# A change to a kernel

A Trainium2 kernel in Tile for eight cores. Each change is traced through the code before it is run; then its result is given, and at the end why.

## The inputs

From the reference program:

~~~python
D_MODEL = 1024
BATCH = 1
SEQ = 256
DEPTH = 1
DEC_BATCH = 1
DEC_SEQ = 512
PAST_LEN = 128
GRID_W = 64
D_MIX = D_MODEL
D_ATTN = D_MIX // 2
D_CONV = D_MIX - D_ATTN
HEAD_DIM = 64
N_HEADS = D_ATTN // HEAD_DIM
NA_ROWS_MAX = 8
NA_COLS = 16
CONV_WIDTH = 31
N_GROUPS = 4
EXPERTS_PER_GROUP = 8
N_EXPERTS = N_GROUPS * EXPERTS_PER_GROUP
TOP_K = 2
D_EXPERT = D_MODEL // 2
MOE_BLOCK = 128
EPS = 1e-6
D_IN = 3 * D_ATTN + 2 * D_CONV
kernel_name = 'hymba_natten_conformer_hmoe_encoder'
_drawn_inputs = setup_float32
def setup_float32(seed: int = 0) -> dict:
    key = jax.random.key(0)
    ks = jax.random.split(key, 24)
    f32 = jnp.float32
    nrm = lambda k, s, sc: jax.random.normal(k, s, f32) * sc
    return {
        'x_prompt': nrm(ks[0], (BATCH, SEQ, D_MODEL), 1.0),
        'x_sample': nrm(ks[1], (DEC_BATCH, DEC_SEQ, D_MODEL), 1.0),
        'norm1_g': 1.0 + nrm(ks[2], (DEPTH, D_MODEL), 0.02),
        'w_in': nrm(ks[3], (DEPTH, D_MODEL, D_IN), D_MODEL ** -0.5),
        'rpb': nrm(ks[4], (DEPTH, N_HEADS, 2 * NA_ROWS_MAX - 1, 2 * NA_COLS - 1), 0.1),
        'attn_out_g': 1.0 + nrm(ks[5], (DEPTH, D_ATTN), 0.02),
        'conv_w': nrm(ks[6], (DEPTH, CONV_WIDTH, D_CONV), CONV_WIDTH ** -0.5),
        'conv_b': nrm(ks[7], (DEPTH, D_CONV), 0.02),
        'conv_ln_g': 1.0 + nrm(ks[8], (DEPTH, D_CONV), 0.02),
        'conv_ln_b': nrm(ks[9], (DEPTH, D_CONV), 0.02),
        'conv_out_g': 1.0 + nrm(ks[10], (DEPTH, D_CONV), 0.02),
        'w_out': nrm(ks[11], (DEPTH, D_MIX, D_MODEL), D_MIX ** -0.5),
        'norm2_g': 1.0 + nrm(ks[12], (DEPTH, D_MODEL), 0.02),
        'w_group': nrm(ks[13], (DEPTH, D_MODEL, N_GROUPS), D_MODEL ** -0.5),
        'b_group': nrm(ks[14], (DEPTH, N_GROUPS), 0.01),
        'w_expert': nrm(ks[15], (DEPTH, N_GROUPS, D_MODEL, EXPERTS_PER_GROUP), D_MODEL ** -0.5),
        'b_expert': nrm(ks[16], (DEPTH, N_GROUPS, EXPERTS_PER_GROUP), 0.01),
        'w_e_gate': nrm(ks[17], (DEPTH, N_EXPERTS, D_MODEL, D_EXPERT), D_MODEL ** -0.5),
        'w_e_up': nrm(ks[18], (DEPTH, N_EXPERTS, D_MODEL, D_EXPERT), D_MODEL ** -0.5),
        'w_e_down': nrm(ks[19], (DEPTH, N_EXPERTS, D_EXPERT, D_MODEL), D_EXPERT ** -0.5),
        'final_g': 1.0 + nrm(ks[20], (D_MODEL,), 0.02),
    }
def setup_float32(seed=0):
    import zlib
    import numpy as np
    out = dict(_drawn_inputs(seed))
    spreads = {}
    factors = {'conv_ln_g': 2.76,
     'conv_out_g': 2.671,
     'b_group': 15.766,
     'b_expert': 15.764,
     'final_g': 8.711,
     'attn_out_g': 4.898,
     'conv_ln_b': 5.516,
     'norm2_g': 3.916}
    for name, (base, spread) in spreads.items():
        noise = np.random.default_rng([zlib.crc32(name.encode()), seed]).standard_normal(out[name].shape)
        drawn = base * np.exp(spread * noise) if base else spread * noise
        out[name] = __import__('jax').numpy.asarray(drawn.astype(out[name].dtype))
    for name, factor in factors.items():
        out[name] = (out[name] * factor).astype(out[name].dtype)
    return out
def setup_inputs():
    return {k: jnp.asarray(v).astype(jnp.bfloat16) for k, v in setup_float32(0).items()}
~~~

## The kernel

This version passes the check below. Parts that the changes do not touch are left out, as marked.

~~~python
from contextlib import ExitStack
import numpy as np
import concourse.bass as bass
import concourse.tile as tile
from concourse import mybir
from concourse.replica_groups import PhysicalAddress, get_dma_mask_from_physical, logical_to_physical_core_id
F32 = mybir.dt.float32
F16 = mybir.dt.float16
BF = mybir.dt.bfloat16
I32 = mybir.dt.int32
U32 = mybir.dt.uint32
ALU = mybir.AluOpType
AF = mybir.ActivationFunctionType
AX = mybir.AxisListType
GROUPS = [list(range(8))]
EPS = 1e-6
NEG = -60000.0
CAP = 128
BIG = 1024.0
def input_shard_spec():
    c8 = ("core_a", "core_b", "hbm")
    return {
        "rpb": (None, c8, None, None),
        "conv_w": (None, None, c8),
        "conv_b": (None, c8),
    }
def _consts():
# ... lines 28 to 32 left out
    pp[127 - ((i // 8) % 4 * 32 + i // 32 * 8 + i % 8), i] = 1.0
    masks = []
    for t in (0, 1, 3):
        col = 16 * t + 15 - (i % 16)
        cs = np.clip(col - 8, 0, 48)[:, None]
        key = (16 * t - 8 + np.arange(32))[None, :]
        masks.append(np.where((key >= cs) & (key < cs + 16), 0.0, NEG))
    for t in range(2):
        col = 32 * t + 31 - (i % 32)
        cs = np.clip(col - 8, 0, 48)[:, None]
        key = (32 * t - 8 + np.arange(48))[None, :]
        masks.append(np.where((key >= cs) & (key < cs + 16), 0.0, NEG))
    iota = np.broadcast_to(1.0 + i[None, :], (128, 128))
    tok = ((i // 16) * 96 + i % 16)[:, None] + 16 * np.arange(6)[None, :]
    parts = [
        ("ident", eye), ("idst", np.tile(np.eye(64), (2, 1))), ("perm_s", ps), ("perm_p", pp),
        ("ms0", masks[0]), ("ms1", masks[1]), ("ms2", masks[2]), ("mp0", masks[3]), ("mp1", masks[4]),
        ("iota", iota), ("tri", (i[:, None] <= i[None, :]).astype(float)), ("ones", np.ones((128, 128))),
        ("tok", tok - BIG), ("blk", np.tile(np.eye(16), (8, 1))), ("ord", np.broadcast_to(3.0 - np.arange(4), (128, 4))),
# ... lines 52 to 57 left out
def kernel(tc, ins, outs):
    nc = tc.nc
    V, S, T, G, Y = nc.vector, nc.scalar, nc.tensor, nc.gpsimd, nc.sync
    x_s, x_p = ins["x_sample"][0], ins["x_prompt"][0]
    out_p, out_s = outs[0][0], outs[1][0]
    cnp, coff = _consts()
    ctx = ExitStack()
# ... lines 65 to 67 left out
    dp = ctx.enter_context(tc.tile_pool(name="dram", bufs=1, space=bass.MemoryType.DRAM))
# ... lines 69 to 72 left out
    cst = kp.tile([128, cnp.shape[1]], F16, name="cst")
    def C(n):
        return cst[:, coff[n][0]:coff[n][0] + coff[n][1]]
    ident, iota, ones16 = C("ident"), C("iota"), C("ones")
    ybuf = wk.tile([128, 1024], F32, name="ybuf")
    hbuf = wk.tile([128, 1024], BF, name="hbuf")
    y, hb = ybuf[0:96], hbuf[0:96]
    xt = [ybuf[:, 512 * i:512 * i + 512].bitcast(BF) for i in range(2)] + [p1.tile([128, 1024], BF, name=f"x{i}") for i in range(2, 6)]
    wraw = p1.tile([128, 8, 5, 64], BF, name="wraw")
    wv = ins["w_in"][0].rearrange("(k p) (s c) -> p k s c", p=128, s=5)
    def load_x(i):
        if i < 4:
            src = x_s.rearrange("(r i c) f -> i r c f", r=8, i=4)[i]
        else:
            src = x_p.rearrange("(r i c) f -> i r c f", r=4, i=2)[i - 4]
        Y.dma_start(out=xt[i][:], in_=src)
    def load_w(s):
        Y.dma_start(out=wraw[:, :, s, :], in_=wv[:, :, s, bass.ds(pid_y * 64, 64)])
    rp = p1.tile([15, 80], BF, name="rp")
    V.memset(rp[:], 0.0)
    pk = p1.tile([48, 128], BF, name="pk")
    V.memset(pk[:], 0.0)
    pk1 = p1.tile([8, 128], BF, name="pk1")
    cwv = ins["conv_w"][0]
    load_x(0)
    S.dma_start(out=pk1[:], in_=ins["norm1_g"][0].rearrange("(k p) -> k p", p=128))
    G.dma_start(out=rp[:, 24:55], in_=ins["rpb"][0][0])
    S.dma_start(out=cst[:, 0:192], in_=cst_d[:, 0:192])
# ... lines 101 to 103 left out
    G.dma_start(out=pk[8:24, 0:64], in_=cwv[0:31:2, :])
    G.dma_start(out=pk[8:23, 64:128], in_=cwv[1:31:2, :])
    G.dma_start(out=pk[24:28, :], in_=ins["conv_out_g"][0].rearrange("(k p) -> k p", p=128))
    G.dma_start(out=pk[28:32, :], in_=ins["attn_out_g"][0].rearrange("(k p) -> k p", p=128))
# ... lines 108 to 114 left out
    scr_s = dp.tile([15, 16, 32], BF, name="scr_s")
    scr_p = dp.tile([7, 32, 48], BF, name="scr_p")
    G.dma_start(out=scr_s[:], in_=bass.AP(rp[:].tensor, rp[:].offset + 16, [list(rp[:].ap[0]), [1, 16], [1, 32]]))
    rq = rp[4:11, :]
    G.dma_start(out=scr_p[:], in_=bass.AP(rq.tensor, rq.offset, [list(rq.ap[0]), [1, 32], [1, 48]]))
    Y.dma_start(out=cst[:, 192:], in_=cst_d[:, 192:])
    bs = p1.tile([128, 8, 32], BF, name="bs")
    bp = p1.tile([128, 4, 48], BF, name="bp")
    sa = scr_s[:]
    Y.dma_start(out=bs[:], in_=bass.AP(sa.tensor, sa.offset, [[32, 128], [512, 8], [1, 32]]))
    sa = scr_p[:]
    Y.dma_start(out=bp[:], in_=bass.AP(sa.tensor, sa.offset, [[48, 128], [1536, 4], [1, 48]]))
    cb = wk.tile([128, 64], BF, name="cb")
    Y.dma_start(out=cb[:], in_=ins["conv_b"][:, :].to_broadcast([128, 64]))
    g2k = wk.tile([128, 8], BF, name="g2k")
    wrb = wk.tile([128, 288], BF, name="wrb")
    xo = wk.tile([96, 1024], BF, name="xo")
    lng = wk.tile([96, 512], BF, name="lng")
    lnb = wk.tile([96, 512], BF, name="lnb")
    fg = wk.tile([96, 1024], BF, name="fg")
    g2r = wk.tile([96, 1024], BF, name="g2r")
    rb = wk.tile([96, 36], BF, name="rb")
    Y.dma_start(out=lng[:], in_=ins["conv_ln_g"][:, :].to_broadcast([96, 512]))
    Y.dma_start(out=lnb[:], in_=ins["conv_ln_b"][:, :].to_broadcast([96, 512]))
    Y.dma_start(out=xo[0:64], in_=x_s.rearrange("(t s) f -> t s f", t=4)[:, bass.ds(pid_y * 16, 16), :])
    Y.dma_start(out=xo[64:96], in_=x_p.rearrange("(t s) f -> t s f", t=2)[:, bass.ds(pid_y * 16, 16), :])
    def late_params():
        Y.dma_start(out=g2k[:], in_=ins["norm2_g"][0].rearrange("(p k) -> p k", k=8))
        Y.dma_start(out=wrb[:, 0:32], in_=ins["w_group"][0].rearrange("(p k) g -> p (k g)", k=8))
        Y.dma_start(out=wrb[:, 32:288].rearrange("p (g x) -> p g x", g=4),
                    in_=ins["w_expert"][0].rearrange("g (p k) e -> p g (k e)", k=8))
        Y.dma_start(out=rb[:, 0:4], in_=ins["b_group"][:, :].to_broadcast([96, 4]))
        Y.dma_start(out=rb[:, 4:36], in_=ins["b_expert"][:, :, :].rearrange("l g e -> l (g e)").to_broadcast([96, 32]))
        Y.dma_start(out=g2r[:], in_=ins["norm2_g"][:, :].to_broadcast([96, 1024]))
        Y.dma_start(out=fg[:], in_=ins["final_g"][:].unsqueeze(0).to_broadcast([96, 1024]))
    hist = []
    def wload(out, in_, hold=None):
        d = Y.dma_start(out=out, in_=in_)
        if hold is not None:
            tc.add_manual_dep(d.ins, hold.ins.name,
                              mybir.DependencyInfo(mybir.DependencyClass.Sync, mybir.DependencyReason.DATA), reason="hold")
        if len(hist) >= 4:
            tc.add_manual_dep(d.ins, hist[-4].ins.name,
                              mybir.DependencyInfo(mybir.DependencyClass.Sync, mybir.DependencyReason.DATA), reason="pace")
        hist.append(d)
    wo_r = wk.tile([128, 8, 1024], BF, name="wo_r")
# ... lines 161 to 165 left out
    zero = wk.tile([128, 1024], BF, name="zero")
    V.memset(zero[:], 0.0)
    accD = dp.tile([768, 1024], BF, name="accD")
    wgA = kp.tile([128, 4, 8, 512], BF, name="wgA")
    wuA = kp.tile([128, 4, 8, 512], BF, name="wuA")
    wdA = kp.tile([128, 4, 4, 1024], BF, name="wdA")
    def expert(g, hold=None, part=slice(0, 3)):
        e = bass.ds(pid_y + 8 * g, 1)
        for a, key, kk in ((wgA[:, g], "w_e_gate", 8), (wuA[:, g], "w_e_up", 8), (wdA[:, g], "w_e_down", 4))[part]:
            src = ins[key][0][e].rearrange("e (k p) f -> p (e k) f", p=128)
            for h in range(4):
                wload(a[:, kk // 4 * h:kk // 4 * (h + 1), :], src[:, kk // 4 * h:kk // 4 * (h + 1), :], hold)
# ... lines 178 to 180 left out
    mhalf = kp.tile([128, 1], F32, name="mhalf")
    G.memset(mhalf[:], -0.5)
    onesb = kp.tile([128, 1], F16, name="onesb")
    G.memset(onesb[:], 1.0)
    zz = p1.tile([128, 832], F16, name="zz")
    G.memset(zz[:], 0.0)
    warm = p1.tile([128, 512], BF, name="warm")
    V.memset(warm[:], 0.0)
    ident32 = kp.tile([128, 128], F32, name="ident32")
    identb = kp.tile([128, 128], BF, name="identb")
    HD = kp.tile([128, 6, 1024], BF, name="HD")
    def after(a, b):
        tc.add_manual_dep(a.ins, b.ins.name,
                          mybir.DependencyInfo(mybir.DependencyClass.NoSync, mybir.DependencyReason.DATA), reason="order")
    sumT = kp.tile([128, 6, 96], BF, name="sumT")
    junkw = kp.tile([128, 1], F32, name="junkw")
    def rpow(dst, mean, pool, tag, n=96):
        t = pool.tile([n, 1], F32, name=f"rp{tag}", bufs=2)
        G.tensor_scalar(t[:], mean, EPS, None, ALU.add)
        G.tensor_tensor(dst, t[:], mhalf[0:n], ALU.pow)
    ET = mybir.EngineType
    order = ExitStack()
    order.enter_context(tc.manual_schedule(engines={ET.PE, ET.Activation, ET.DVE, ET.Pool}))
    hT = p1.tile([128, 8, 768], F16, name="hT")
    wf = wraw[:].bitcast(F16)
    send_a = wk.tile([64, 8, 96], F16, name="send_a")
    send_c = wk.tile([128, 6, 64], F16, name="send_c")
    ra8 = wk.tile([64, 8, 96], F16, name="ra8")
    rc = wk.tile([96, 8, 64], F16, name="rc")
    psx = ExitStack()
    ps = psx.enter_context(tc.psum_pool(name="ps1", bufs=1))
    if True:
        wps = ps.tile([128, 512], F32, name="pc", bufs=1)
# ... lines 214 to 216 left out
        g1t = kp.tile([128, 8], F32, name="g1t")
        def g1_cols():
            V.tensor_copy(identb[:], ident)
            gkp = ps.tile([128, 8], BF, name="tp", bufs=2)
            T.transpose(gkp[:], pk1[:], identb[0:8, 0:8])
            V.tensor_copy(g1t[:], gkp[:])
        def fold(s, e):
            e.tensor_tensor(wf[:, :, s], wraw[:, :, s], g1t[:].unsqueeze(2).to_broadcast([128, 8, 64]), ALU.mult)
        xns = {}
        def norm_a(i):
            ss = p1.tile([128, 1], F32, name="ss", bufs=3)
            S.activation(hbuf[:], xt[i][:], AF.Square, scale=1.0 / 32, accum_out=ss[:])
            rs = p1.tile([128, 1], F32, name="rs", bufs=3)
            rpow(rs[:], ss[:], p1, "x", 128)
            xns[i] = rs
        def norm_b(i):
            xn = p1.tile([128, 1024], F16, name="xn", bufs=2)
            V.tensor_scalar(xn[:], xt[i][:], xns[i][:], None, ALU.mult)
            tp = ps.tile([128, 8, 128], F16, name="tp", bufs=2)
            for k in range(8):
                T.transpose(tp[:, k, :].rearrange("p (a r c) -> p r a c", r=8 if i < 4 else 4, c=8),
                            xn[:, 128 * k:128 * k + 128], ident)
            xns[i] = tp
        def busy(n):
            for _ in range(n):
                T.matmul(wps[:], warm[:, 0:128], warm[:], start=True, stop=True)
        def norm_c(i):
            (S.copy if i >= 3 else V.tensor_copy)(hT[:, :, 128 * i:128 * i + 128], xns[i][:])
        qT = p1.tile([64, 768], F16, name="qT")
        kT = p1.tile([64, 768], F16, name="kT")
        def proj_qk(j):
            pq = ps.tile([128, 512], F32, name="ot" if j == 2 else "mm", bufs=2 if j == 2 else 3)
            for k in range(8):
                T.matmul(pq[:, 0:256], wf[:, k, 0:2, :], hT[:, k, 256 * j:256 * j + 256], start=(k == 0), stop=(k == 7))
            return pq
        def proj_z(j, pq):
            o, n = 256 * j, 256
            pz = ps.tile([128, 512], F32, name="mm", bufs=3)
            na = 4 if j < 2 else 8
            nr = 8 if j < 2 else 4
            for k in range(8):
                T.matmul(pz[:, 0:n], wf[:, k, 3:5, :], hT[:, k, o:o + n].rearrange("p (a r c) -> p r a c", a=na, c=8),
                         start=(k == 0), stop=(k == 7))
            return o, n, na, nr, pq, pz
        def proj_out(j, st):
# ... lines 262 to 264 left out
            th = p1.tile([64, 256], F32, name="th", bufs=2)
            S.activation(th[:], pz[64:128, 0:n], AF.Tanh, scale=0.5)
            w = 8 * na
            for half, d in ((0, 15), (64, 14)):
                zo = d + (32 * j if j < 2 else 544)
                dst = zz[half:half + 64, zo:zo + 64 * (nr - 1) + w]
                dst = bass.AP(dst.tensor, dst.offset, [list(dst.ap[0]), [64, nr], [1, w]])
                V.scalar_tensor_tensor(dst, th[:].rearrange("p (r c) -> p r c", r=nr), 1.0,
                                       pz[0:64, 0:n].rearrange("p (r c) -> p r c", r=nr), ALU.add, ALU.mult)
        pv = ps.tile([128, 8, 64], F32, name="ot", bufs=2)
        vt = p1.tile([128, 8, 64], F16, name="vt")
        blocks = {}
        spec = [("s", 8, 24), ("s", 24, 40), ("s", 40, 56), ("s", 0, 8), ("s", 56, 64), ("p", 24, 40), ("p", 0, 24), ("p", 40, 64)]
        def vproj(bs_):
            for b in bs_:
                w, c0, c1 = spec[b]
                nr = 8 if w == "s" else 4
                m = nr * (c1 - c0)
                o = (0 if w == "s" else 512) + nr * c0
                blocks[(w, c0, c1)] = (b, m)
                for k in range(8):
                    T.matmul(pv[0:m, b, :], hT[:, k, o:o + m], wf[:, k, 2, :], start=(k == 0), stop=(k == 7))
# ... lines 287 to 309 left out
        pkp = ps.tile([128, 48], BF, name="ot", bufs=2)
        T.transpose(pkp[:], pk[:], identb[0:48, 0:48])
        pkt = kp.tile([128, 48], F32, name="pkt")
# ... lines 313 to 325 left out
        cwh = p1.tile([128, 16], F16, name="cwh")
        G.tensor_scalar(cwh[:], pkt[:, 8:24], 0.5, None, ALU.mult)
        dg = p1.tile([128, 16, 64], F16, name="dg")
# ... lines 329 to 331 left out
        for n in range(3):
            t = p1.tile([128, 8, 32], F16, name=f"bms{n}")
            G.tensor_tensor(t[:], bs[:], C(f"ms{n}").unsqueeze(1).to_broadcast([128, 8, 32]), ALU.add)
            bm_s.append(t)
        for n in range(2):
            t = p1.tile([128, 4, 48], F16, name=f"bmp{n}")
# ... lines 338 to 342 left out
        pc = ps.tile([128, 6, 64], F32, name="pc", bufs=1)
        def conv(t):
            o = 128 * t if t < 4 else 544 + 128 * (t - 4)
            for i in range(16):
                T.matmul(pc[:, t, :], zz[:, o + 2 * i:o + 2 * i + 128], dg[:, i, :], start=(i == 0), stop=(i == 15))
        def conv_send():
            V.tensor_tensor(send_c[:], pc[:], cb[:].unsqueeze(1).to_broadcast([128, 6, 64]), ALU.add)
            with tc.collective(replica_groups=GROUPS, shared_outs=[rc[:]], sems=1) as cc:
                n2 = cc.remote_dma_broadcast_einops(rc[:], send_c[:], remote_sem=cc.sems[0],
                                                    rearrange="R (S q) t f -> S (t q) R f", sizes={"q": 16, "t": 6})
                cc.wait_inc(cc.sems[0], n2, acquire=[rc[:]])
        cT = wk.tile([128, 4, 96], F16, name="cT")
        g8 = kp.tile([64, 8], F32, name="g8")
        def cv1():
            V.tensor_scalar(c1[:], c5[:], s_c[:], 0.5, ALU.mult, ALU.mult)
            ctp = ps.tile([128, 4, 96], F16, name="pc", bufs=1)
            for k in range(4):
                T.transpose(ctp[:, k, :], c1[:, 128 * k:128 * k + 128], ident[0:96, 0:96])
            V.tensor_tensor(cT[:], ctp[:], pkt[:, 24:28].unsqueeze(2).to_broadcast([128, 4, 96]), ALU.mult)
            V.tensor_copy(g8[:, 0:8:2], pkt[0:64, 28:32])
            V.tensor_copy(g8[:, 1:8:2], pkt[64:128, 28:32])
        def cv2():
            for h in range(2):
                hs = slice(512 * h, 512 * h + 512)
                pm = ps.tile([128, 512], F32, name="mm", bufs=3)
                for k in range(4):
                    T.matmul(pm[0:96], cT[:, k, :], wo[:, 4 + k, hs], start=(k == 0), stop=(k == 3))
                V.tensor_tensor(y[:, hs], pm[0:96], xo[:, hs], ALU.add)
# ... lines 371 to 379 left out
        def att1(job):
            w, i, q, kk, nr, base, bm, bl = job
            lo, hi = bl[0][1], bl[1][2]
            nk = hi - lo
            a0 = lo - base
            sc = ps.tile([128, nr * nk], F32, name="mm", bufs=3)
            T.matmul(sc[:], C("perm_" + w), bm[:, :, a0:a0 + nk].rearrange("p r (a c) -> p a r c", c=8), start=True, stop=False)
            T.matmul(sc[:], q, kk[:, nr * lo:nr * hi], start=False, stop=True)
            return sc
        def att1b(job, sc):
            w, i, q, kk, nr, base, bm, bl = job
            nk = bl[1][2] - bl[0][1]
            nm = p1.tile([128, 1], F32, name="nm", bufs=4)
            V.tensor_reduce(nm[:], sc[:], AX.X, ALU.max, negate=True)
            pp = p1.tile([128, nr * nk], F16, name=f"pp{w}{nk}", bufs=3)
            rsum = p1.tile([128, 1], F32, name="rsum", bufs=4)
            S.activation(pp[:], sc[:], AF.Exp, bias=nm[:], accum_out=rsum[:])
            return pp, rsum
        def att2(job, st):
# ... lines 399 to 402 left out
            rr = p1.tile([128, 1], F32, name="rr", bufs=2)
            V.reciprocal(rr[:], rsum[:])
            pn = p1.tile([128, nr * nk], F16, name=f"pn{w}{nk}", bufs=3)
            G.tensor_scalar(pn[:], pp[:], rr[:], None, ALU.mult)
            pt = ps.tile([128, 2, 128], F16, name="tp", bufs=2)
# ... lines 408 to 411 left out
        def att2b(job, pt):
            w, i, q, kk, nr, base, bm, bl = job
            ptb = p1.tile([128, 2, 128], F16, name="ptb", bufs=2)
            ot = ps.tile([64, 128], F32, name="ot", bufs=2)
            for n, key in enumerate(bl):
                b, m = blocks[key]
                S.copy(ptb[0:m, n, :], pt[0:m, n, :])
            return ptb, ot
        def att3(job, st):
            w, i, q, kk, nr, base, bm, bl = job
            ptb, ot = st
            for n, key in enumerate(bl):
                b, m = blocks[key]
                T.matmul(ot[:], vt[0:m, b, :], ptb[0:m, n, :].rearrange("p (a r c) -> p r a c", r=nr, c=8), start=(n == 0), stop=(n == 1))
            if w == "s":
                S.copy(sav[:, 0:4, :, i, :], ot[:].rearrange("p (t r q) -> p t r q", t=4, r=2))
            else:
                ov = ot[:].rearrange("p (t r c q) -> p t r c q", t=2, r=2, c=2)
                for r in range(2):
                    (V.tensor_copy if r else S.copy)(sav[:, 4:6, r, 2 * i:2 * i + 2, :], ov[:, :, r])
        vproj(range(5))
        proj_out(2, st2)
# ... lines 434 to 449 left out
        g2f = wk.tile([128, 8], F32, name="g2f")
        wr = wk.tile([128, 8, 36], F32, name="wr")
        def rfold():
            G.tensor_copy(g2f[:], g2k[:])
            G.tensor_tensor(wr[:, :, 0:4], wrb[:, 0:32].rearrange("p (k g) -> p k g", k=8),
                            g2f[:].unsqueeze(2).to_broadcast([128, 8, 4]), ALU.mult)
            for g in range(4):
                G.tensor_tensor(wr[:, :, 4 + 8 * g:12 + 8 * g], wrb[:, 32 + 64 * g:96 + 64 * g].rearrange("p (k e) -> p k e", k=8),
                                g2f[:].unsqueeze(2).to_broadcast([128, 8, 8]), ALU.mult)
# ... lines 459 to 461 left out
        st = lnp.tile([96, 6], F32, name="st")
        mv = lnp.tile([96, 2], F32, name="mv")
        rsd = lnp.tile([96, 1], F32, name="rsd")
        c1 = lnp.tile([96, 512], F16, name="c1")
        c4 = lnp.tile([96, 512], F16, name="c4")
        c5 = lnp.tile([96, 512], F16, name="c5")
        sc4 = lnp.tile([96, 1], F32, name="sc4")
        s_c = lnp.tile([96, 1], F32, name="s_c")
        def ln1():
            V.bn_stats(st[:], rcf)
            V.bn_aggr(mv[:], st[:])
            rpow(rsd[:], mv[:, 1:2], lnp, "c")
        def ln2a():
            V.tensor_scalar(c1[:], rcf, mv[:, 0:1], rsd[:], ALU.subtract, ALU.mult)
            V.tensor_tensor(c1[:], c1[:], lng[:], ALU.mult)
        def ln2b():
            V.tensor_tensor(c1[:], c1[:], lnb[:], ALU.add)
            S.activation(c4[:], c1[:], AF.Tanh, scale=0.5)
        def ln3a():
            V.scalar_tensor_tensor(c5[:], c4[:], 1.0, c1[:], ALU.add, ALU.mult)
        def ln3b():
            S.activation(c4[:], c5[:], AF.Square, scale=2048 ** -0.5, accum_out=sc4[:])
            rpow(s_c[:], sc4[:], lnp, "c")
        for i in range(2, 9):
# ... lines 486 to 504 left out
        cv2()
    with tc.collective(replica_groups=GROUPS, shared_outs=[ra8[:]], sems=1) as cc:
        n1 = cc.remote_dma_broadcast_einops(ra8[:], send_a[:], remote_sem=cc.sems[0], rearrange="R p S f -> S p R f")
        cc.wait_inc(cc.sems[0], n1, acquire=[ra8[:]])
    rfold()
    pst.close()
    p2 = pst.enter_context(tc.sbuf_pool(name="p2", bufs=1))
    info = wk.tile([96, 8, 4], F16, name="info")
    if True:
        wps = ps.tile([128, 512], F32, name="pc", bufs=1)
        def keep_warm(n):
            for _ in range(n):
                T.matmul(wps[:], identb[:], wo_b, start=True, stop=True)
        wo_b = zero[:, 0:512]
        keep_warm(4)
        rag = p2.tile([128, 4, 96], F16, name="rag")
        for n in range(2):
            V.tensor_tensor(rag[64 * n:64 * n + 64], ra8[:, n:8:2, :], g8[:, n:8:2].unsqueeze(2).to_broadcast([64, 4, 96]), ALU.mult)
        asq = p2.tile([128, 4, 96], F16, name="asq")
        for n in range(2):
            S.activation(asq[64 * n:64 * n + 64], ra8[:, n:8:2, :], AF.Square)
        pss = ps.tile([96, 1], F32, name="ot", bufs=2)
        s_a = p2.tile([96, 1], F32, name="s_a")
        mss = p2.tile([96, 1], F32, name="mss")
        yss = p2.tile([96, 2], F32, name="yss")
        yT = p2.tile([128, 8, 96], F32, name="yT")
        pms = []
        for h in range(2):
            hs = slice(512 * h, 512 * h + 512)
            pm = ps.tile([128, 512], F32, name="mm", bufs=3)[0:96]
# ... lines 535 to 542 left out
        yg = p2.tile([96, 1024], F32, name="yg")
        keep_warm(3)
        for h in range(2):
            hs = slice(512 * h, 512 * h + 512)
            V.scalar_tensor_tensor(y[:, hs], pms[h], s_a[:], y[:, hs], ALU.mult, ALU.add)
            jy = p2.tile([96, 512], F32, name="jy", bufs=1)
            S.activation(jy[:], y[:, hs], AF.Square, scale=1.0 / 32, accum_out=yss[:, h:h + 1])
        G.tensor_tensor(yg[:, 512:1024], y[:, 512:1024], g2r[:, 512:1024], ALU.mult)
        V.tensor_tensor(yg[:, 0:512], y[:, 0:512], g2r[:, 0:512], ALU.mult)
        r2 = wk.tile([96, 1], F32, name="r2")
        ysum = p2.tile([96, 1], F32, name="ysum")
        yps = []
        for h in range(2):
            yp = ps.tile([128, 4, 96], F32, name="tp", bufs=2)
# ... lines 557 to 562 left out
        S.copy(yT[:, 4:8, :], yps[1][:])
        S.activation(hb[:, 0:512], yg[:, 0:512], AF.Copy, scale=r2[:])
        S.activation(hb[:, 512:1024], yg[:, 512:1024], AF.Copy, scale=r2[:])
        keep_warm(2)
        pl = ps.tile([96, 36], F32, name="ot", bufs=2)
        for k in range(8):
            T.matmul(pl[:], yT[:, k, :], wr[:, k, :], start=(k == 0), stop=(k == 7))
        L = p2.tile([96, 36], F32, name="L")
        V.scalar_tensor_tensor(L[:], pl[:], r2[:], rb[:], ALU.mult, ALU.add)
    psx.close()
    ngm = p2.tile([96, 1], F32, name="ngm")
    V.tensor_reduce(ngm[:], L[:, 0:4], AX.X, ALU.max, negate=True)
    ge = p2.tile([96, 4], F32, name="ge")
    gs = p2.tile([96, 1], F32, name="gs")
    S.activation(ge[:], L[:, 0:4], AF.Exp, bias=ngm[:], accum_out=gs[:])
    pen = p2.tile([96, 4], F32, name="pen")
    V.tensor_scalar(pen[:], L[:, 0:4], ngm[:], 0.0, ALU.add, ALU.is_lt)
    em = p2.tile([96, 4, 8], F32, name="em")
# ... lines 581 to 583 left out
    rgs = p2.tile([96, 1], F32, name="rgs")
    V.reciprocal(rgs[:], gs[:])
    top = p2.tile([96, 8], F32, name="top")
    V.max(top[:], emf)
    nv1 = p2.tile([96, 1], F32, name="nv1")
    V.tensor_scalar(nv1[:], top[:, 0:1], -1.0, None, ALU.mult)
    ee = p2.tile([96, 32], F32, name="ee")
    S.activation(ee[:], emf, AF.Exp, bias=nv1[:])
    gsel = p2.tile([96, 32], F32, name="gsel")
    den = p2.tile([96, 1], F32, name="den")
    V.scalar_tensor_tensor(gsel[:], emf, top[:, 1:2], ee[:], ALU.is_ge, ALU.mult, accum_out=den[:])
    rden = p2.tile([96, 1], F32, name="rden")
# ... lines 596 to 604 left out
    rt = wk.tile([128, 6, 4], F16, name="rt")
    with tc.collective(replica_groups=GROUPS, shared_outs=[HD[:], rt[:]], sems=3) as cc:
        n1 = cc.remote_dma_broadcast_einops(HD[:, :, 0:512], hb[:, 0:512], remote_sem=cc.sems[0], repeat="R (t q) f -> S (R q) t f", sizes={"q": 16, "t": 6})
        n2 = cc.remote_dma_broadcast_einops(rt[:], info[:], remote_sem=cc.sems[1], rearrange="R (t q) S f -> S (R q) t f", sizes={"q": 16, "t": 6})
        n3 = cc.remote_dma_broadcast_einops(HD[:, :, 512:1024], hb[:, 512:1024], remote_sem=cc.sems[2], repeat="R (t q) f -> S (R q) t f", sizes={"q": 16, "t": 6})
        cc.wait_inc(cc.sems[1], n2, acquire=[rt[:]])
        cc.wait_inc(cc.sems[0], n1, acquire=[HD[:, :, 0:512]])
        cc.wait_inc(cc.sems[2], n3, acquire=[HD[:, :, 512:1024]])
    pst.close()
    p4 = pst.enter_context(tc.sbuf_pool(name="p4", bufs=1))
    rcv = [p4.tile([128, 2, 1024], BF, name=f"rcv{n}") for n in range(3)]
    oall = wo_r[0:96]
    yhl = p4.tile([96, 2, 1024], BF, name="yhl")
    comb = ExitStack()
    cc = comb.enter_context(tc.collective(replica_groups=GROUPS, shared_outs=[r[:] for r in rcv], sems=3))
    p3s = ExitStack()
    p3 = p3s.enter_context(tc.sbuf_pool(name="p3", bufs=1))
    m16 = p3.tile([128, 6, 4], F16, name="m16")
    V.tensor_scalar(m16[:], rt[:], 0.0, None, ALU.is_gt)
    posm = p3.tile([128, 6, 4], F16, name="posm")
    cnt = p3.tile([128, 4], F32, name="cnt")
    ti = p3.tile([128, 6, 4, 2], F16, name="ti")
    V.tensor_copy(ti[:, :, :, 0], C("tok").unsqueeze(2).to_broadcast([128, 6, 4]))
    V.tensor_copy(ti[:, :, :, 1], rt[:])
    def pick_slots(pos, e=None):
        sel = p3.tile([128, 6, CAP], BF, name="sel", bufs=5)
        (e or V).tensor_tensor(sel[:], iota.unsqueeze(1).to_broadcast([128, 6, CAP]), pos.unsqueeze(2).to_broadcast([128, 6, CAP]), ALU.is_equal)
        return sel
    def slot_info(pi, sel, info_cols):
        for t in range(6):
            T.matmul(pi, sel[:, t, :], info_cols(t), start=(t == 0), stop=(t == 5))
    def slot_ids(pi):
        idx = p3.tile([128, 1], U32, name="idx", bufs=5)
        V.tensor_scalar(idx[:], pi[:, 0:1], BIG, None, ALU.add)
        gate = p3.tile([128, 1], F32, name="gate", bufs=5)
        V.tensor_copy(gate[:], pi[:, 1:2])
        return idx, gate
    def collect(sel, xp, n=None):
        for k in range(8):
            for t in range(6):
                a, b = xp[k // 4][:, k % 4, :], sel[:, t, :]
                if n is not None:
                    a, b = a.shape_from_register(n), b.shape_from_register(n)
                T.matmul(a, HD[:, t, 128 * k:128 * k + 128], b, start=(t == 0), stop=(t == 5))
    def keep(xp):
        xg = p3.tile([128, 8, 128], BF, name="xg", bufs=3)
        V.tensor_copy(xg[:, 0:4], xp[0][:])
        S.copy(xg[:, 4:8], xp[1][:])
        return xg
    def down(ps, hid, w, idx, gate):
        yb = p3.tile([128, 1024], BF, name="yb", bufs=2)
        for h in range(2):
            py = ps.tile([128, 512], F32, name="py", bufs=3)
            for f in range(4):
                T.matmul(py[:], hid[:, f, :], w(f, h), start=(f == 0), stop=(f == 3))
            if h:
                S.activation(yb[:, 512:1024], py[:], AF.Copy, scale=gate[:])
            else:
                V.tensor_scalar(yb[:, 0:512], py[:], gate[:], None, ALU.mult)
        G.indirect_dma_start(accD[:], bass.IndirectOffsetOnAxis(ap=idx[:], axis=0), yb[:], None,
                             bounds_check=767, oob_is_err=False)
    def gate_up(g, xg, acc, n=None):
        pg, pu = acc
        for dst, w in ((pg, wgA), (pu, wuA)):
            for f in range(4):
                for k in range(8):
                    a, b = dst[:, f, :], xg[:, k, :]
                    if n is not None:
                        a, b = a.shape_from_register(n), b.shape_from_register(n)
                    T.matmul(a, w[:, g, k, 128 * f:128 * f + 128], b, start=(k == 0), stop=(k == 7))
    def hidden(acc):
        pg, pu = acc
        sg = p3.tile([128, 4, 128], F32, name="sgl", bufs=2)
        S.activation(sg[:], pg[:], AF.Silu)
        hid = p3.tile([128, 4, 128], BF, name="hid", bufs=3)
        V.tensor_tensor(hid[:], sg[:], pu[:], ALU.mult)
        return hid
    def down_of(ps, g, hid, idx, gate):
        down(ps, hid, lambda f, h: wdA[:, g, f, 512 * h:512 * h + 512], idx, gate)
    key = p3.tile([128, 4], F32, name="key")
    kmx = p3.tile([128, 1], F32, name="kmx")
    oh = p3.tile([128, 4], F32, name="oh")
    xs = p3.tile([128, 3], F32, name="xs")
    jk = p3.tile([128, 4], F32, name="jk")
    pos5 = p3.tile([128, 6], F16, name="pos5")
    pos5f = p3.tile([128, 6], F32, name="pos5f")
    ti5 = p3.tile([128, 6, 2], F16, name="ti5")
    gt5 = p3.tile([128, 6], F32, name="gt5")
    def fullest():
        V.scalar_tensor_tensor(key[:], cnt[:], 4.0, C("ord"), ALU.mult, ALU.add)
        V.tensor_reduce(kmx[:], key[:], AX.X, ALU.max)
        V.tensor_scalar(oh[:], key[:], kmx[:], None, ALU.is_equal)
    def which():
        V.scalar_tensor_tensor(jk[:], oh[:], 1.0, C("ord"), ALU.mult, ALU.mult, accum_out=xs[:, 1:2])
        V.tensor_scalar(xs[:, 1:2], xs[:, 1:2], -1.0, 3.0, ALU.mult, ALU.add)
    def overflow_slots():
        ohb = oh[:].unsqueeze(1).to_broadcast([128, 6, 4])
        pick = p3.tile([128, 6, 4], F32, name="pick", bufs=2)
        V.tensor_tensor(pick[:], posm[:], ohb, ALU.mult)
        V.tensor_reduce(pos5f[:], pick[:], AX.X, ALU.add)
        V.tensor_scalar(pos5[:], pos5f[:], -float(CAP), None, ALU.add)
        sl = pick_slots(pos5[:])
        pick2 = p3.tile([128, 6, 4], F32, name="pick", bufs=2)
        V.tensor_tensor(pick2[:], rt[:], ohb, ALU.mult)
        V.tensor_reduce(gt5[:], pick2[:], AX.X, ALU.add)
        V.tensor_copy(ti5[:, :, 0], C("tok"))
        V.tensor_copy(ti5[:, :, 1], gt5[:])
        return sl
    def overflow_tile(ps, xg5, xp, acc, gs_, idx, gate):
        hid = p3.tile([128, 4, 128], BF, name="hid", bufs=3)
        pg, pu = [b[:].rearrange("p f n -> p (f n)") for b in acc]
        sg = p3.tile([128, 4, 128], F32, name="sgl", bufs=2)
        sgf = sg[:].rearrange("p f n -> p (f n)")
        hx = p3.tile([128, 512], BF, name="hx")
        for k in range(8):
            T.matmul(pg, xg5[:, k, :], wgA[:, bass.ds(gs_, 1), k, :].squeeze(1), start=(k == 0), stop=(k == 7))
        S.activation(sgf, pg, AF.Silu)
        up = [pu[:, 0:256], xp[0][:].rearrange("p f n -> p (f n)")[:, 0:256]]
        for h in range(2):
            for k in range(8):
                T.matmul(up[h], xg5[:, k, :], wuA[:, bass.ds(gs_, 1), k, 256 * h:256 * h + 256].squeeze(1), start=(k == 0), stop=(k == 7))
        hp = ps.tile([128, 512], F32, name="py", bufs=3)
        hpb = hp[:].bitcast(BF).rearrange("p (k n) -> p k n", k=8)
        for h in range(2):
            V.tensor_tensor(hx[:, 256 * h:256 * h + 256], sgf[:, 256 * h:256 * h + 256], up[h], ALU.mult)
            for f in (2 * h, 2 * h + 1):
                T.transpose(hpb[:, f, :], hx[:, 128 * f:128 * f + 128], identb[:])
            V.tensor_copy(hid[:, 2 * h:2 * h + 2], hpb[:, 2 * h:2 * h + 2])
        down(ps, hid, lambda f, h: wdA[:, bass.ds(gs_, 1), f, 512 * h:512 * h + 512].squeeze(1), idx, gate)
    order.enter_context(tc.manual_schedule(engines={ET.PE, ET.Activation, ET.DVE, ET.Pool}))
    PEONLY = [mybir.EngineType.PE]
    sr = [T.shape_register(g) for g in range(5)]
    ci = p3.tile([1, 4], I32, name="ci")
    xi = p3.tile([1, 8], I32, name="xi")
    with tc.psum_pool(name="ps3", bufs=1) as ps:
        bank = []
        for name in ("xpa", "xpb", "pg0", "pu0"):
            b = ps.tile([128, 4, 128], F32, name=name)
            bank.append(b)
            for _ in range(2):
                T.matmul(b[:].rearrange("p f n -> p (f n)"), zero[:, 0:128], zero[:, 0:512], start=True, stop=True)
        xp, acc = bank[0:2], bank[2:4]
        sm = ps.tile([128, 64], F32, name="sm", bufs=1)
        pcn = sm[:, 0:4]
        pp_ = sm[:, 4:28].rearrange("p (t g) -> p t g", t=6)
        pis = [sm[:, 40 + 2 * g:42 + 2 * g] for g in range(5)]
        for t in range(6):
            T.matmul(pcn, ones16, m16[:, t, :], start=(t == 0), stop=(t == 5))
        V.tensor_scalar(ci[:], pcn[0:1], 1.0, float(CAP), ALU.max, ALU.min)
        T.matmul(pp_, C("tri"), m16[:], start=True, stop=False, skip_group_check=True)
        for t in range(5):
            T.matmul(pp_[:, t + 1:6, :], ones16, m16[:, t, :].unsqueeze(1).to_broadcast([128, 5 - t, 4]),
                     start=False, stop=(t == 4), skip_group_check=True)
        V.tensor_tensor(posm[:], pp_, m16[:], ALU.mult)
        sel = [pick_slots(posm[:, :, 0])]
        _, ns = nc.values_load_multi_w_load_instructions(
            ci[0:1, :], engines=PEONLY, min_val=1, max_val=CAP, skip_runtime_bounds_check_because="clamped to 1..CAP just above")
        T.move_shape([sr[0]], [[(1, ns[0])]])
        collect(sel[0], xp, sr[0])
        for g in range(1, 4):
            T.move_shape([sr[g]], [[(1, ns[g])]])
        sel.append(pick_slots(posm[:, :, 1]))
        xgs = {0: keep(xp)}
        sel.append(pick_slots(posm[:, :, 2]))
        sel.append(pick_slots(posm[:, :, 3]))
        V.tensor_copy(cnt[:], pcn)
        fullest()
        hids, routes = {}, {}
        for g in range(4):
            gate_up(g, xgs[g], acc, sr[g])
            slot_info(pis[g], sel[g], lambda t, g=g: ti[:, t, g, :])
            if g < 3:
                collect(sel[g + 1], xp, sr[g + 1])
            hids[g] = hidden(acc)
            if g < 3:
                xgs[g + 1] = keep(xp)
            routes[g] = slot_ids(pis[g])
            if g == 0:
                G.memset(oall.rearrange("p a b -> p (a b)").bitcast(F32), 0.0)
                sel.append(overflow_slots())
                rnd = p3.tile([128, 4], F32, name="rnd")
                V.tensor_scalar(rnd[:], cnt[:], float(CAP), None, ALU.is_gt)
                for j in range(2, 6):
                    V.scalar_tensor_tensor(rnd[:], cnt[:], float(CAP * j), rnd[:], ALU.is_gt, ALU.add)
                V.tensor_reduce(xs[:, 0:1], rnd[:], AX.X, ALU.add)
                which()
                V.tensor_reduce(xs[:, 2:3], cnt[:], AX.X, ALU.max)
                V.tensor_scalar(xs[:, 2:3], xs[:, 2:3], -float(CAP), 1.0, ALU.add, ALU.max)
                V.tensor_scalar(xs[:, 2:3], xs[:, 2:3], float(CAP), None, ALU.min)
                V.tensor_copy(xi[:, 4:7], xs[0:1, :])
                V.tensor_scalar(xi[:, 7:8], xs[0:1, 0:1], -1.0, 0.0, ALU.add, ALU.max)
            if g == 2:
                slot_info(pis[4], sel[4], lambda t: ti5[:, t, :])
                routes[4] = slot_ids(pis[4])
            if g in (1, 2):
                down_of(ps, g - 1, hids[g - 1], *routes[g - 1])
            if g == 1:
                V.tensor_copy(yhl[:, 0], y[:])
                V.tensor_tensor(yhl[:, 1], y[:], yhl[:, 0], ALU.subtract)
            if g == 2:
                n5 = nc.values_load(xi[0:1, 6:7], engines=PEONLY, min_val=1, max_val=CAP)
                T.move_shape([sr[4]], [[(1, n5)]])
                gs_ = nc.values_load(xi[0:1, 5:6], engines=PEONLY, min_val=0, max_val=3)
        collect(sel[4], xp, sr[4])
        xg5 = keep(xp)
        down_of(ps, 2, hids[2], *routes[2])
        down_of(ps, 3, hids[3], *routes[3])
        order.close()
        over = nc.values_load(xi[0:1, 4:5], min_val=0, max_val=20)
        with tc.If(over > 0):
            order.enter_context(tc.manual_schedule(engines={ET.PE, ET.Activation, ET.DVE, ET.Pool}))
            overflow_tile(ps, xg5, xp, acc, gs_, *routes[4])
            order.close()
    with tc.If(over > 1):
        more = nc.values_load(xi[0:1, 7:8], min_val=0, max_val=20)
        with tc.For_i(0, more):
            V.scalar_tensor_tensor(cnt[:], oh[:], -float(CAP), cnt[:], ALU.mult, ALU.add)
            V.scalar_tensor_tensor(posm[:], oh[:].unsqueeze(1).to_broadcast([128, 6, 4]), -float(CAP), posm[:], ALU.mult, ALU.add)
            fullest()
            sl = overflow_slots()
            which()
            V.tensor_copy(xi[:, 5:6], xs[0:1, 1:2])
            gr = nc.values_load(xi[0:1, 5:6], engines=PEONLY, min_val=0, max_val=3)
            with tc.psum_pool(name="ps4", bufs=1) as ps:
                pi = ps.tile([128, 2], F32, name="sm", bufs=1)
                slot_info(pi[:], sl, lambda t: ti5[:, t, :])
                ids = slot_ids(pi[:])
                b = [ps.tile([128, 4, 128], F32, name=f"pg{n}") for n in range(4)]
                collect(sl, b[0:2])
                overflow_tile(ps, keep(b[0:2]), b[0:2], b[2:4], gr, *ids)
    p3s.close()
    av = accD[:].rearrange("(s n x) f -> n s x f", s=8, n=3)
    ns = [cc.remote_dma_broadcast_einops(rcv[n][:], av[n], remote_sem=cc.sems[n],
                                         rearrange="R S (t q) f -> S (R q) t f", sizes={"q": 16}) for n in range(3)]
    for n in range(3):
        cc.wait_inc(cc.sems[n], ns[n], acquire=[rcv[n][:]])
    comb.close()
    p5 = pst.enter_context(tc.sbuf_pool(name="p5", bufs=1))
    fin = tc.collective(replica_groups=GROUPS, shared_outs=[oall], sems=3)
    order.enter_context(tc.manual_schedule(engines={ET.PE, ET.Activation, ET.DVE, ET.Pool}))
    with tc.psum_pool(name="ps5", bufs=1) as ps, fin as cc:
        pzs = [[ps.tile([96, 512], F32, name=f"pz{n}{h}") for h in range(2)] for n in range(3)]
        rows3 = [slice(32 * n, 32 * n + 32) for n in range(3)]
        hs2 = [slice(0, 512), slice(512, 1024)]
        for n in range(3):
            for h in range(2):
                for m in range(2):
                    T.matmul(pzs[n][h][rows3[n]], identb[0:96, rows3[n]], yhl[:, m, hs2[h]], start=(m == 0), stop=False)
        for n in range(3):
            for h in range(2):
                for t in range(2):
                    T.matmul(pzs[n][h][rows3[n]], sumT[:, 2 * n + t, rows3[n]], rcv[n][:, t, hs2[h]], start=False, stop=(t == 1))
        outs3 = [p5.tile([96, 1024], BF, name=f"o{n}")[rows3[n]] for n in range(3)]
        zss = [p5.tile([96, 2], F32, name=f"zss{n}")[rows3[n]] for n in range(3)]
        zm, r3 = [[p5.tile([96, 1], F32, name=f"{nm}{n}")[rows3[n]] for n in range(3)] for nm in ("zm", "r3")]
        zr = [p5.tile([96, 512], F32, name=f"zr{n}")[rows3[n]] for n in range(3)]
        def squares(n):
            for h in range(2):
                jz = p5.tile([96, 512], BF, name="jz", bufs=2)[rows3[n]]
                S.activation(jz, pzs[n][h][rows3[n]], AF.Square, scale=1.0 / 32, accum_out=zss[n][:, h:h + 1])
        def rstd(n):
            V.tensor_scalar(zm[n], zss[n][:, 0:1], zss[n][:, 1:2], EPS, ALU.add, ALU.add)
            G.tensor_tensor(r3[n], zm[n], mhalf[rows3[n]], ALU.pow)
        def scale_v(n, h):
            V.scalar_tensor_tensor(outs3[n][:, hs2[h]], pzs[n][h][rows3[n]], r3[n], fg[rows3[n], hs2[h]], ALU.mult, ALU.mult)
        def scale_a(n):
            S.activation(zr[n], pzs[n][1][rows3[n]], AF.Copy, scale=r3[n])
            G.tensor_tensor(outs3[n][:, 512:1024], zr[n], fg[rows3[n], 512:1024], ALU.mult)
        def send_rows(n):
            rows, o = rows3[n], outs3[n]
            for arm in tc.SwitchCoreId([ET.Pool]):
                me, node = arm.logical % 8, arm.pa.node_id
                first = arm.logical - me
                phys = [logical_to_physical_core_id(first + r, node, trn_type="TRN2") for r in range(8)]
                masks = [get_dma_mask_from_physical(p, phys[0]) for p in phys]
                to = PhysicalAddress.from_phys(phys[0])
                if me == 0:
                    if n == 0:
                        cc.wait_entry_barrier(synchronizes=[oall])
                    cc.wait_inc(cc.sems[n], sum(m_.bit_count() for m_ in masks[1:]), acquire=[oall[rows]])
                else:
                    cc.remote_dma(oall[rows, me, :], o, remote_sem=cc.sems[n], pid=to.pnc,
                                  routing_id=to.rid, dma_engine_mask=masks[me])
        squares(0)
        rstd(0)
        squares(1)
        squares(2)
        scale_v(0, 0)
        rstd(1)
        scale_v(0, 1)
        send_rows(0)
        scale_v(1, 0)
        rstd(2)
        scale_a(1)
        send_rows(1)
        scale_v(2, 0)
        scale_a(2)
        send_rows(2)
        order.close()
    for t in range(6):
        dst = (out_s if t < 4 else out_p)[128 * (t % 4):128 * (t % 4) + 128, :].rearrange("(r q) f -> q r f", r=8)
        e = S if t == 5 else Y
        e.dma_start(out=dst[:, 0, :], in_=outs3[t // 2][16 * (t % 2):16 * (t % 2) + 16])
        e.dma_start(out=dst[:, 1:8, :], in_=oall[16 * t:16 * t + 16, 1:8])
    pst.close()
    ctx.close()
~~~

## The check

Each version is built for the chip and then run in the instruction-level simulator with its race detector on. The run must end, and the outputs must be finite and agree with the reference within bounds. A version can fail by a data race, a semaphore race, a deadlock, NaN or inf, wrong values, a read of memory that it has not written, or a refusal by the build. The simulator fills memory that was never written with NaN and refuses most reads of bytes that still belong to an earlier tile. Tile gives a tile its slot at its first write; tiles of one tag take their slots in the order in which the code first writes them, while other ready work may be reordered; a deadlock over slots is found when the kernel is built.

## Change 1, to the kernel above

~~~diff
--- before.py
+++ after.py
@@ -840,7 +840,7 @@
         cc.wait_inc(cc.sems[n], ns[n], acquire=[rcv[n][:]])
     comb.close()
     p5 = pst.enter_context(tc.sbuf_pool(name="p5", bufs=1))
-    fin = tc.collective(replica_groups=GROUPS, shared_outs=[oall], sems=3)
+    fin = tc.collective(replica_groups=GROUPS, shared_outs=[oall[:, 1:8]], sems=3)
     order.enter_context(tc.manual_schedule(engines={ET.PE, ET.Activation, ET.DVE, ET.Pool}))
     with tc.psum_pool(name="ps5", bufs=1) as ps, fin as cc:
         pzs = [[ps.tile([96, 512], F32, name=f"pz{n}{h}") for h in range(2)] for n in range(3)]
@@ -854,10 +854,9 @@
             for h in range(2):
                 for t in range(2):
                     T.matmul(pzs[n][h][rows3[n]], sumT[:, 2 * n + t, rows3[n]], rcv[n][:, t, hs2[h]], start=False, stop=(t == 1))
-        outs3 = [p5.tile([96, 1024], BF, name=f"o{n}")[rows3[n]] for n in range(3)]
+        outs3 = [oall[rows3[n], 0] for n in range(3)]
         zss = [p5.tile([96, 2], F32, name=f"zss{n}")[rows3[n]] for n in range(3)]
         zm, r3 = [[p5.tile([96, 1], F32, name=f"{nm}{n}")[rows3[n]] for n in range(3)] for nm in ("zm", "r3")]
-        zr = [p5.tile([96, 512], F32, name=f"zr{n}")[rows3[n]] for n in range(3)]
         def squares(n):
             for h in range(2):
                 jz = p5.tile([96, 512], BF, name="jz", bufs=2)[rows3[n]]
@@ -867,9 +866,6 @@
             G.tensor_tensor(r3[n], zm[n], mhalf[rows3[n]], ALU.pow)
         def scale_v(n, h):
             V.scalar_tensor_tensor(outs3[n][:, hs2[h]], pzs[n][h][rows3[n]], r3[n], fg[rows3[n], hs2[h]], ALU.mult, ALU.mult)
-        def scale_a(n):
-            S.activation(zr[n], pzs[n][1][rows3[n]], AF.Copy, scale=r3[n])
-            G.tensor_tensor(outs3[n][:, 512:1024], zr[n], fg[rows3[n], 512:1024], ALU.mult)
         def send_rows(n):
             rows, o = rows3[n], outs3[n]
             for arm in tc.SwitchCoreId([ET.Pool]):
@@ -880,8 +876,8 @@
                 to = PhysicalAddress.from_phys(phys[0])
                 if me == 0:
                     if n == 0:
-                        cc.wait_entry_barrier(synchronizes=[oall])
-                    cc.wait_inc(cc.sems[n], sum(m_.bit_count() for m_ in masks[1:]), acquire=[oall[rows]])
+                        cc.wait_entry_barrier(synchronizes=[oall[:, 1:8]])
+                    cc.wait_inc(cc.sems[n], sum(m_.bit_count() for m_ in masks[1:]), acquire=[oall[rows, 1:8]])
                 else:
                     cc.remote_dma(oall[rows, me, :], o, remote_sem=cc.sems[n], pid=to.pnc,
                                   routing_id=to.rid, dma_engine_mask=masks[me])
@@ -895,16 +891,16 @@
         send_rows(0)
         scale_v(1, 0)
         rstd(2)
-        scale_a(1)
+        scale_v(1, 1)
         send_rows(1)
         scale_v(2, 0)
-        scale_a(2)
+        scale_v(2, 1)
         send_rows(2)
         order.close()
     for t in range(6):
-        dst = (out_s if t < 4 else out_p)[128 * (t % 4):128 * (t % 4) + 128, :].rearrange("(r q) f -> q r f", r=8)
-        e = S if t == 5 else Y
-        e.dma_start(out=dst[:, 0, :], in_=outs3[t // 2][16 * (t % 2):16 * (t % 2) + 16])
-        e.dma_start(out=dst[:, 1:8, :], in_=oall[16 * t:16 * t + 16, 1:8])
+        dst = out_s if t < 4 else out_p
+        tt = t if t < 4 else t - 4
+        (S if t == 5 else Y).dma_start(
+            out=dst[128 * tt:128 * tt + 128, :].rearrange("(r q) f -> q r f", r=8), in_=oall[16 * t:16 * t + 16])
     pst.close()
     ctx.close()
~~~

### Trace

1. Hunks in order.
- `fin` shares `oall[:, 1:8]` instead of `oall`, still with `sems=3`.
- `outs3[n]` changes from rows of a p5 tile `o{n}` to `oall[rows3[n], 0]`. Tiles `o0..o2` and `zr0..zr2` disappear.
- `scale_a` (ScalarE into `zr`, then Pool multiply) is deleted.
- In `send_rows`, the barrier's `synchronizes` and the `acquire` narrow to slots 1:8.
- `scale_a(1)` and `scale_a(2)` become `scale_v(1, 1)` and `scale_v(2, 1)` on DVE.
- The two output DMAs per `t` merge into one, reading `oall[16*t:16*t+16]`. The row offset is now written through `tt`.

2. Shapes. `oall = wo_r[0:96]`, with `wo_r` `[128, 8, 1024]` BF, so `oall` is `[96, 8, 1024]`, 16384 bytes per partition. Slot 0 takes bytes 0 to 2047 and slots 1:8 take 2048 to 16383. `oall[rows3[n], 0]` is `[32, 1024]` on partitions 0-31, 32-63 and 64-95. `outs3[n][:, hs2[h]]` is `[32, 512]`, which matches `pzs[n][h][rows3[n]]` and `fg[rows3[n], hs2[h]]`. The shapes agree on all three trips.

3. Legality of the added DVE instructions. `scale_v(1, 1)` reads `pzs[1][1]` at partition 32 (PSUM, the only PSUM tensor), `r3[1]` at 32 and `fg` at 32, and writes bf16 to SBUF at 32. `scale_v(2, 1)` does the same at 64. The Trainium skill's VectorE page describes a hang behind an instruction whose two SBUF tensor inputs start in different quadrants; here one tensor input is in PSUM, and the scalar shares fg's quadrant. That closes the operand question.

4. Who else touches PSUM for those halves? `squares(n)` has ScalarE read `pzs[n][1]` earlier. The value `r3[n]` comes through `zss[n]`, `zm[n]` and `G.tensor_tensor(r3[n], zm[n], mhalf..., ALU.pow)`, so `scale_v(n, 1)` cannot begin before both squares of that n finish. Each `pz{n}{h}` is 512 fp32, one full bank, six in all. While DVE reads `pz11`, ScalarE may be in `squares(2)` on `pz20` or `pz21`, which are other banks. No collision arises.

5. Queue orders. DVE: zm0, s(0,0), zm1, s(0,1), s(1,0), zm2, s(1,1), s(2,0), s(2,1). Pool: pow0, pow1, send0, pow2, send1, send2.
Does core 0's Pool wait in send0 hold up anything the others need? It waits for the other seven cores' row-block 0. They reach send0 after pow0 and pow1, which need only their own squares. pow2 on core 0 is then late, but no peer waits on core 0's rows. Core 0's `scale_v(2, *)` waits for pow2, which follows the seven arrivals. No cycle. The removed Pool multiplies sat before send1 and send2. Their ordering of `o` before the send is replaced by the DVE write to `oall[rows, 0]` before `cc.remote_dma(oall[rows, me, :], o, ...)`, a read-after-write on a tile, which Tile orders with a semaphore.

6. The memory moved into `oall`: can slot 0 still be under another writer? `G.memset(oall.rearrange(...).bitcast(F32), 0.0)` at g == 0 writes all of it, slot 0 included. `scale_v(n, h)` later writes slot 0: a WAW on the same tile, tracked across Pool and DVE. Earlier matmul readers of `wo_r` or a view (`wo[:, 4 + k, hs]`; the definition is left out) lie before the memset in the code, as `cv2()` does. Nothing of an earlier tile is in play, because `wo_r` lives in `wk` and is never reallocated in the tail.

7. Remote writes against local ones. Core me, 1 to 7, writes core 0's `oall[rows, me, :]`: for me=1 bytes 2048-4095, for me=4 bytes 8192-10239, for me=7 bytes 14336-16383. Core 0's DVE writes bytes 0-2047 only. The bytes are disjoint, so local slot 0 may be written while slots 1:8 are shared.
Does narrowing `shared_outs` leave a destination outside? The `else` arm excludes me=0, so every destination is in 1:8.
Does readiness still follow the memset of core 0's slots? The memset overlaps `oall[:, 1:8]`, so the entry of `fin` still depends on it, and `synchronizes=[oall[:, 1:8]]` names the same region. The peers' data cannot be overwritten by the zeros.

8. Could tracking coarser than bytes bring back a conflict? If slots 0 and 1:8 were taken as overlapping, `scale_v(1, 0)` would wait after core 0's `wait_inc` of n=0, or after a peer's send of n=0. Those need only peers' pow0/pow1 and core 0's entry signal, all earlier. That would cost time but close no loop.

9. Semaphores. Core 0 waits on `cc.sems[n]` for `sum(m_.bit_count() for m_ in masks[1:])`, one semaphore per n, with seven senders each using `masks[me]`. Counts, indices and the three semaphores are untouched. Source and destination are both 32 rows of 2048 bytes, as before.

10. Final DMAs. For t=0 the source is `oall[0:16]`, `[16, 8, 1024]`, and the destination rows 0:128 as `(r q) f -> q r f` with r=8, q=16, also `[16, 8, 1024]`. Element (q, r) goes to row 16r+q, which matches `xo` holding rows `128*t + 16*pid + q`. For t=3 the source is rows 48:64 and destination 384:512 of `out_s`. For t=4, `tt`=0 with source 64:80; for t=5, `tt`=1 with source 80:96 on the ACT queue, into `out_p[128:256]`. The old `t % 4` gives the same offsets. Dim 0 steps single partitions, and the later dims stay inside the row, as the Trainium skill's DMA page requires of the later dims.

11. What orders that single read? For t=2 (rows 32:48) slot 0 was written by `scale_v(1, 0)` and `scale_v(1, 1)`; slots 1:8 on core 0 are acquired by `acquire=[oall[rows, 1:8]]` with rows 32:64. Both overlap the read, so the DMA waits for both. The narrowed acquire no longer names slot 0, but slot 0 is now a local DVE result with its own dependency. On cores 1 to 7 slots 1:8 hold the memset zeros, so nothing unwritten is read; their slot 0 is the locally computed block.

12. Numerics. `scale_a` computed `pz * r3` in fp32, then times `fg`, to bf16. `scale_v` computes the same product with fp32 internals and one bf16 output. No bound is strained. p5 loses tiles, so space only shrinks.

13. Weighing. No step ended in a fault. The riskiest new access is the DVE write of `oall[rows3[n], 0]` while peers write the same tile on core 0; it is closed by `shared_outs=[oall[:, 1:8]]` together with `me == 0` being excluded from the senders, which keeps bytes 0-2047 local. The remaining doubt is whether the builder accepts a sub-slice as a shared output, which no printed line decides against. The forecast is that the version passes.

Verdict before the run: it passes the check (chance of passing: 87 in 100).

### Result

The version passed the check.

## Why change 1 passed

A near version read memory that it had not written, or went out of bounds:

~~~text
concourse.bass_interp.WorkerFailure: Worker process crashed during simulation: 1 (exit code 1), 2 (exit code 1), 3 (exit code 1), 4 (exit code 1), 5 (exit code 1), 7 (exit code 1), 8 (exit code 1)
Worker 1 raised ValueError: o0_2060: access pattern [[16384, 2], [1, 16384]] at element offset 0, with 2-byte elements, spans bytes [0, 32768) of each partition, counted from the tensor's first byte there, but the tensor's bytes there are [0, 2048). On trn2 a run past the end does not wrap into the next partition: it lands on whatever is allocated after the tensor in the same one. Keep the access inside the tensor, or allocate one tensor that covers the whole range
[cut]
~~~

From that version to this one (the hunks that bear on the fault; 3 others are left out):

~~~diff
--- before.py
+++ after.py
@@ -898,9 +898,9 @@
         send_rows(2)
         order.close()
-    for n in range(3):
-        dst = (out_s if n < 2 else out_p)[256 * (n % 2):256 * (n % 2) + 256, :].rearrange("(t r q) f -> t q r f", t=2, r=8)
-        Y.dma_start(out=dst[:, :, 0, :], in_=outs3[n].rearrange("(t q) f -> t q f", t=2))
-        for t in range(2):
-            Y.dma_start(out=dst[t][:, 1:8, :], in_=oall[32 * n + 16 * t:32 * n + 16 * t + 16, 1:8])
+    for t in range(6):
+        dst = out_s if t < 4 else out_p
+        tt = t if t < 4 else t - 4
+        (S if t == 5 else Y).dma_start(
+            out=dst[128 * tt:128 * tt + 128, :].rearrange("(r q) f -> q r f", r=8), in_=oall[16 * t:16 * t + 16])
     pst.close()
     ctx.close()
~~~

The place most easily broken is the final store. It reads `in_=oall[16 * t:16 * t + 16]`, a `[16, 8, 1024]` source whose leading dim is the 16 partitions, with 8 × 1024 elements (16384 bytes) inside each row of `oall`. The grouping by `t` is done by slicing, and `rearrange("(r q) f -> q r f", r=8)` is applied only on the DRAM side.

The near version instead regrouped the SBUF side: `outs3[n].rearrange("(t q) f -> t q f", t=2)`. That makes `t` dim 0, stepping 16 rows × 1024 = 16384 elements, and the 16 `q` rows fold with `f` into `[1, 16384]`. The message prints exactly `[[16384, 2], [1, 16384]]` on `o0`: 32768 bytes per partition against the 2048 the tile owns. The rule is on the Trainium skill's SBUF and DMA pages: partitions come from dim 0 alone, and later dims run on inside the partition. The message gives the second half: a run past the end does not wrap into the next partition.

The other new risk, peers writing `oall` on core 0 while DVE fills slot 0, is closed because every sender has `me` from 1 to 7, so bytes 0-2047 stay local, while `acquire=[oall[rows, 1:8]]` makes the later store wait for the remote slots. The slots' zeroing precedes `fin`.

On a chip. No chip run of this version is shown, and a pass in the simulator leaves that open.

The trace in hindsight. The forecast was right. Step 10 decided it ("Dim 0 steps single partitions"), with steps 7 and 11 for slot 0.

Step 4 is false: "While DVE reads `pz11`, ScalarE may be in `squares(2)`". `rstd(2)` stands before `scale_v(1, 1)` on DVE and reads `zss[2]`, so `squares(2)` is finished.

Step 5 is false: pow2 "follows the seven arrivals". `wait_inc` holds no engine; core 0's later accesses of the acquired `oall[rows, 1:8]` wait. There too, pow0 and pow1 "need only their own squares" omits `zm[n]`; zm1 queues behind `scale_v(0, 0)`.

Step 8 is false: "need only peers' pow0/pow1" omits the peers' `scale_v(0, 0)` and `scale_v(0, 1)`, which write the sent rows.

Step 6 rested on `wo`, whose definition is left out. The pass settles step 13's doubt: the sub-slice is accepted as a shared output.

To carry over. When output DMAs are merged or regrouped, check that the SBUF side keeps single partitions as dim 0 and that the split into blocks is done by slicing or on the DRAM side. When a local result moves into a shared buffer, check that no sender's slot index reaches it.
